# A change to a kernel

A Trainium2 kernel in Tile. Each change is traced through the code before it is run; then its result is given, and at the end why.

## The inputs

From the reference program:

~~~python
D_MODEL = 1024
BATCH = 1
SEQ = 512
DEPTH = 1
CHUNK = 64
LEFT_CHUNKS = 8
HEAD_DIM = 64
N_HEADS_A = 8
N_HEADS_B = 8
WIDTH_A = N_HEADS_A * HEAD_DIM
WIDTH_B = N_HEADS_B * HEAD_DIM
MAX_REL = 128
N_REL = 2 * MAX_REL + 1
QUERY_BLOCK = 128
D_FF = 2816
CONV_WIDTH = 3
IN_WIDTH = 3 * WIDTH_A + 3 * WIDTH_B + 2 * D_MODEL
EPS = 1e-6
kernel_name = "hybrid_chunked_stickbreaking_convglu_block"
_drawn_inputs = setup_inputs
def setup_inputs(seed: int = 0) -> dict:
    key = jax.random.key(seed)
    ks = jax.random.split(key, 16)
    f32 = jnp.float32
    nrm = lambda k, shape, scale: jax.random.normal(k, shape, f32) * scale
    return {
        "x": nrm(ks[0], (BATCH, SEQ, D_MODEL), 1.0),
        "norm1_g": 1.0 + nrm(ks[1], (DEPTH, D_MODEL), 0.02),
        "w_in": nrm(ks[2], (DEPTH, D_MODEL, IN_WIDTH), D_MODEL ** -0.5),
        "q_norm_g": 1.0 + nrm(ks[3], (DEPTH, HEAD_DIM), 0.02),
        "k_norm_g": 1.0 + nrm(ks[4], (DEPTH, HEAD_DIM), 0.02),
        "rel_bias": nrm(ks[5], (DEPTH, N_HEADS_A, N_REL), 0.2),
        "w_branch_a": nrm(ks[6], (DEPTH, WIDTH_A, D_MODEL), WIDTH_A ** -0.5),
        "w_branch_b": nrm(ks[7], (DEPTH, WIDTH_B, D_MODEL), WIDTH_B ** -0.5),
        "w_out": nrm(ks[8], (DEPTH, D_MODEL, D_MODEL), D_MODEL ** -0.5),
        "norm2_g": 1.0 + nrm(ks[9], (DEPTH, D_MODEL), 0.02),
        "w_ffn_up": nrm(ks[10], (DEPTH, D_MODEL, 2 * D_FF), D_MODEL ** -0.5),
        "ffn_conv_w": nrm(ks[11], (DEPTH, CONV_WIDTH, 2 * D_FF), CONV_WIDTH ** -0.5),
        "ffn_conv_b": nrm(ks[12], (DEPTH, 2 * D_FF), 0.01),
        "w_ffn_down": nrm(ks[13], (DEPTH, D_FF, D_MODEL), D_FF ** -0.5),
    }
def setup_inputs(seed=0):
    import zlib
    import numpy as np
    out = dict(_drawn_inputs(seed))
    spreads = {}
    factors = {'norm1_g': 5.496,
     'q_norm_g': 8.0,
     'k_norm_g': 8.0,
     'rel_bias': 4.946,
     'norm2_g': 3.915,
     'ffn_conv_b': 8.0}
    for name, (base, spread) in spreads.items():
        noise = np.random.default_rng([zlib.crc32(name.encode()), seed]).standard_normal(out[name].shape)
        drawn = base * np.exp(spread * noise) if base else spread * noise
        out[name] = __import__('jax').numpy.asarray(drawn.astype(out[name].dtype))
    for name, factor in factors.items():
        out[name] = (out[name] * factor).astype(out[name].dtype)
    return out
~~~

## The kernel

This version passes the check below.

~~~python
from contextlib import ExitStack
import concourse.bass as bass
import concourse.tile as tile
from concourse import mybir
from concourse.masks import make_identity
from concourse._compat import with_exitstack
F32 = mybir.dt.float32
F32R = mybir.dt.float32r
AF = mybir.ActivationFunctionType
ALU = mybir.AluOpType
AX = mybir.AxisListType
PSUM = bass.MemoryType.PSUM
P = 128
S = 512
D = 1024
NT = S // P
NK = D // P
DFF = 2816
NF = DFF // P
DH = 64
EPS = 1e-6
NEG = -3.0e38
R_G1 = 0
R_G2 = 8
R_QG = 16
R_KG = 17
R_CW = 18
R_CB = R_CW + 3 * 2 * NF
N_ROWS = R_CB + 2 * NF
HALF_ROWS = N_ROWS // 2
@with_exitstack
def block_kernel(ctx: ExitStack, tc: tile.TileContext, x, params, rbx, w_in,
                 w_ba, w_bb, w_out, w_up, w_down, out):
    nc = tc.nc
    V, A, G, PE, SP = nc.vector, nc.scalar, nc.gpsimd, nc.tensor, nc.sync
    wp = ctx.enter_context(tc.tile_pool(name="wp", bufs=2))
    cp = ctx.enter_context(tc.tile_pool(name="cp", bufs=1))
    A.preload_act_table_set("exp_and_others")
    WARM = 3
    ident = cp.tile([P, P], F32, tag="ident", name="ident")
    make_identity(nc, ident)
    par = cp.tile([P, N_ROWS], F32, tag="par", name="par")
    nhalf = cp.tile([P, 8], F32, tag="nhalf", name="nhalf")
    G.memset(nhalf, -0.5)
    qg8 = cp.tile([P, 1], F32, tag="qg8", name="qg8")
    reset = cp.tile([P, S], F32, tag="reset", name="reset")
    G.memset(reset, 0.0)
    G.affine_select(reset, reset, pattern=[[-1, S]], compare_op=ALU.is_gt, fill=1.0,
                    base=S - P - 1, channel_multiplier=1)
    def rstd_of(ss, n, width, name):
        r = cp.tile([P, 8], F32, tag="rs", name=name, bufs=4)
        V.tensor_scalar(r[:, :n], ss, 1.0 / width, EPS, op0=ALU.mult, op1=ALU.add)
        G.tensor_tensor(r[:, :n], r[:, :n], nhalf[:, :n], op=ALU.pow)
        return r
    w0 = w_in[0]
    def win_cols(c0):
        return [(slice(0, 256), w0[:, c0:c0 + 256].rearrange("(k p) c -> p k c", p=P))]
    def win_pair(p):
        return [(slice(0, 128), w0[:, 1536 + P * p:1664 + P * p].rearrange("(k p) c -> p k c", p=P)),
                (slice(128, 256), w0[:, 2048 + P * p:2176 + P * p].rearrange("(k p) c -> p k c", p=P))]
    def wup_pair(j):
        wu = w_up[0]
        return [(slice(0, 128), wu[:, P * j:P * j + P].rearrange("(k p) c -> p k c", p=P)),
                (slice(128, 256), wu[:, DFF + P * j:DFF + P * j + P].rearrange("(k p) c -> p k c", p=P))]
    def branch_half(w, i):
        return [(slice(0, 512), w[0][:, 512 * i:512 * i + 512].rearrange("(k p) c -> p k c", p=P))]
    def rows_pair(w, i):
        return [(slice(0, 1024), w[0][256 * i:256 * i + 256, :].rearrange("(k p) c -> p k c", p=P))]
    chunks = {}
    order = []
    def add(key, kn, views):
        chunks[key] = (kn, views)
        order.append(key)
    fill_order = ["qA0", "kA0", "vA0", "qA1", "kA1", "vA1", "gA0", "vB0", "gA1", "qkB0", "gA2", "qkB1",
                  "gA3", "vB1", "yA0", "qkB2", "yA1", "qkB3"]
    cols = {"qA": 0, "kA": 512, "vA": 1024, "vB": 2560, "gA": 3072}
    for key in fill_order:
        i = int(key[-1])
        if key.startswith("qkB"):
            add(key, 8, win_pair(i))
        elif key.startswith("yA"):
            add(key, 4, branch_half(w_ba, i))
        else:
            add(key, 8, win_cols(cols[key[:2]] + 256 * i))
    for i in range(4):
        add(f"gB{i}", 8, win_cols(4096 + 256 * i))
    for i in range(2):
        add(f"yB{i}", 4, branch_half(w_bb, i))
    for i in range(4):
        add(f"wo{i}", 2, rows_pair(w_out, i))
    for j in range(NF):
        add(f"up{j}", 8, wup_pair(j))
    for j in range(NF // 2):
        add(f"dn{j}", 2, rows_pair(w_down, j))
    raws, splits = {}, {}
    def load(i):
        if i < len(order):
            for _ in load_parts(i, 1):
                pass
    def load_parts(i, parts):
        key = order[i]
        kn, views = chunks[key]
        raw = wp.tile([P, 2048], F32, tag="raw", name=f"raw_{key}")
        r3 = raw.rearrange("p (k c) -> p k c", k=kn)
        n = kn // parts
        for j in range(parts):
            for sl, ap in views:
                SP.dma_start(r3[:, j * n:(j + 1) * n, sl], ap[:, j * n:(j + 1) * n, :])
            raws[i] = raw
            yield
    def split_gen(i, pieces):
        if i >= len(order):
            return
        key = order[i]
        kn, _ = chunks[key]
        raw = raws.pop(i)
        hi = wp.tile([P, 2048], F32R, tag="whi", name=f"whi_{key}")
        lo = wp.tile([P, 2048], F32R, tag="wlo", name=f"wlo_{key}")
        splits[key] = (hi.rearrange("p (k c) -> p k c", k=kn), lo.rearrange("p (k c) -> p k c", k=kn))
        w = 2048 // pieces
        for j in range(pieces):
            sl = slice(j * w, (j + 1) * w)
            A.copy(hi[:, sl], raw[:, sl])
            E = G if i < 3 and (i > 0 or j % 2) else V
            E.tensor_tensor(lo[:, sl], raw[:, sl], hi[:, sl].bitcast(F32), op=ALU.subtract)
            if j == pieces - 1:
                load(i + 2)
            yield
    pos = {k: i for i, k in enumerate(order)}
    def run_chunk(key, body, pieces=4):
        sp = split_gen(pos[key] + 1, pieces)
        hi, lo = splits.pop(key)
        for _ in body(hi, lo):
            next(sp, None)
            yield
        for _ in sp:
            pass
    def mm3(ps, sh, sl, mh, ml, first, last):
        PE.matmul(ps, sh, mh, start=first, stop=False)
        PE.matmul(ps, sh, ml, start=False, stop=False)
        PE.matmul(ps, sl, mh, start=False, stop=last)
    hth = cp.tile([P, NK, S], F32R, tag="hth", name="hth")
    htl = cp.tile([P, NK, S], F32R, tag="htl", name="htl")
    xs = cp.tile([P, NT, D], F32, tag="xs", name="xs")
    gb = cp.tile([P, D], F32, tag="gb", name="gb")
    ap_ctx = ExitStack()
    def apool(name):
        return ap_ctx.enter_context(tc.tile_pool(name=name, bufs=1))
    pool_v, pool_st, pool_qn, pool_pt, pool_wk, pool_o = [
        apool(n) for n in ("pv", "pst", "pqn", "ppt", "pwk", "po")]
    ps_ctx = ExitStack()
    pp = ps_ctx.enter_context(tc.tile_pool(name="pp", bufs=1, space=PSUM))
    def ptile(tag, bufs, name):
        return pp.tile([P, S], F32, tag=tag, name=name, bufs=bufs)
    NSC = 2
    SC = lambda n: ptile("sc", NSC, n)
    TR = lambda n: ptile("tr", 2, n)
    PV = lambda n: ptile("pv", 1, n)
    MM = lambda n: ptile("mm", 5 - NSC, n)
    def load_x(t):
        SP.dma_start(xs[:, t, :], x[0, t * P:(t + 1) * P, :])
    grow = pool_pt.tile([1, D], F32, tag="ptl", name="grow", bufs=2)
    prow = pool_o.tile([HALF_ROWS, 2, P], F32, tag="of", name="prow")
    SP.dma_start(grow, params[R_G1:R_G1 + 8, :].rearrange("r c -> (r c)").unsqueeze(0))
    load_x(0)
    first = load_parts(0, 2)
    next(first)
    load_x(1)
    next(first)
    for t in range(2, NT):
        load_x(t)
    load(1)
    for i in range(2):
        SP.dma_start(prow[:, i, :], params[i * HALF_ROWS:(i + 1) * HALF_ROWS, :])
    warm = pool_pt.tile([P, 1280], F32R, tag="pth", name="warm", bufs=2)
    V.memset(warm[:, 0:512].bitcast(F32), 0.0)
    pw = MM("warm")
    for i in range(WARM):
        PE.matmul(pw, warm[:, 0:P], warm[:, 0:512], start=True, stop=True)
    ones = pool_o.tile([1, P], F32, tag="oh", name="ones", bufs=4)
    V.memset(ones, 1.0)
    g1 = []
    for i in range(2):
        ps = SC(f"g1b{i}")
        PE.matmul(ps, ones, grow[:, i * 512:(i + 1) * 512], start=True, stop=True)
        g1.append(ps)
    def norm_T(src, xn, gain, t, psum, nm):
        ss = cp.tile([P, 1], F32, tag="ss", name=f"ss_{nm}{t}", bufs=4)
        dump = pool_st.tile([P, D], F32, tag="skh", name=f"dump_{nm}{t}", bufs=2)
        A.activation(dump, src, AF.Square, accum_out=ss)
        rs = rstd_of(ss, 1, D, f"rs_{nm}{t}")
        for b in range(2):
            cs = slice(b * 512, (b + 1) * 512)
            V.scalar_tensor_tensor(xn[:, cs], src[:, cs], rs[:, 0:1], gain[b], op0=ALU.mult, op1=ALU.mult)
            ps = psum(f"tp_{nm}{t}{b}")
            for k in range(4):
                PE.transpose(ps[:, k * P:(k + 1) * P], xn[:, (4 * b + k) * P:(4 * b + k + 1) * P], ident)
            p3 = ps.rearrange("p (k q) -> p k q", k=4)
            hv = hth[:, 4 * b:4 * b + 4, t * P:(t + 1) * P]
            A.copy(hv, p3)
            V.tensor_tensor(htl[:, 4 * b:4 * b + 4, t * P:(t + 1) * P], p3, hv.bitcast(F32), op=ALU.subtract)
    sp0 = split_gen(0, 4)
    for t in range(NT):
        xn = pool_qn.tile([P, D], F32, tag=("qn", "kn")[t % 2], name=f"xn1{t}")
        norm_T(xs[:, t, :], xn, g1, t, TR, "n1")
        if t == 0:
            for _ in sp0:
                pass
    kg = par[:, R_KG:R_KG + 1]
    for i in range(2):
        ps = TR(f"parT{i}")
        PE.transpose(ps[:, :HALF_ROWS], prow[:, i, :], ident[:HALF_ROWS, :HALF_ROWS])
        A.copy(par[:, i * HALF_ROWS:(i + 1) * HALF_ROWS], ps[:, :HALF_ROWS])
    V.tensor_scalar_mul(qg8, par[:, R_QG:R_QG + 1], 0.125)
    vts, qns, kns, stk = {}, {}, {}, {}
    def tok_groups(hi, lo, name, evac):
        for tp in range(2):
            ps = MM(f"{name}_{tp}")
            for j in range(2):
                t = 2 * tp + j
                o = ps[:, j * 256:(j + 1) * 256]
                for k in range(NK):
                    ts_ = slice(t * P, (t + 1) * P)
                    mm3(o, hth[:, k, ts_], htl[:, k, ts_], hi[:, k, :], lo[:, k, :], k == 0, k == NK - 1)
                if j == 1:
                    evac(tp, ps)
                yield
    def v_body(key):
        def body(hi, lo):
            vt = pool_v.tile([P, NT, 4, P], F32R, tag="v", name=f"v_{key}", bufs=2)
            vts[key] = vt
            def evac(tp, ps):
                p4 = ps.rearrange("p (t h d) -> p t h d", t=2, h=4)
                dst = vt[:, 2 * tp:2 * tp + 2]
                A.copy(dst[:, :, :, 0:DH], p4)
                V.tensor_tensor(dst[:, :, :, DH:P], p4, dst[:, :, :, 0:DH].bitcast(F32), op=ALU.subtract)
            yield from tok_groups(hi, lo, key, evac)
        return body
    def qk_body(key, store):
        def body(hi, lo):
            qn = pool_qn.tile([P, NT, 256], F32, tag="qn" if key[0] == "q" else "kn", name=f"n_{key}")
            store[key] = qn
            def evac(tp, ps):
                sq = pool_wk.tile([P, S], F32, tag="wa", name=f"sq_{key}{tp}", bufs=4)
                A.activation(sq, ps, AF.Square)
                ss = cp.tile([P, 8], F32, tag="ss8", name=f"ss_{key}{tp}", bufs=2)
                V.reduce_sum(ss, sq.rearrange("p (h d) -> p h d", d=DH), axis=AX.X)
                rs = rstd_of(ss, 8, DH, f"rs_{key}{tp}")
                V.tensor_tensor(qn[:, 2 * tp:2 * tp + 2, :].rearrange("p t (h d) -> p (t h) d", d=DH),
                                ps.rearrange("p (h d) -> p h d", d=DH),
                                rs.unsqueeze(2).to_broadcast([P, 8, DH]), op=ALU.mult)
            yield from tok_groups(hi, lo, key, evac)
        return body
    def stack_tiles(name):
        q = pool_st.tile([P, 2, S], F32R, tag="sq", name=f"sq_{name}", bufs=2)
        kh = pool_st.tile([P, 2, S], F32R, tag="skh", name=f"skh_{name}", bufs=2)
        kl = pool_st.tile([P, S], F32R, tag="skl", name=f"skl_{name}", bufs=2)
        stk[name] = (q, kh, kl)
        return q, kh, kl
    LO, HI = slice(0, 64), slice(64, 128)
    def stack_q(q, ps, scale):
        sc = lambda sl: scale if isinstance(scale, float) else scale[sl]
        for h, (own, oth) in enumerate(((LO, HI), (HI, LO))):
            A.activation(q[own, h, :], ps[own, :], AF.Copy, scale=sc(own))
            V.scalar_tensor_tensor(q[oth, h, :], ps[own, :], sc(own), q[own, h, :].bitcast(F32),
                                   op0=ALU.mult, op1=ALU.subtract)
    def stack_k(kh, kl, ps, scale):
        sc = lambda sl: scale if isinstance(scale, float) else scale[sl]
        for h, (own, oth) in enumerate(((LO, HI), (HI, LO))):
            A.activation(kh[own, h, :], ps[own, :], AF.Copy, scale=sc(own))
            V.scalar_tensor_tensor(kl[own, :], ps[own, :], sc(own), kh[own, h, :].bitcast(F32),
                                   op0=ALU.mult, op1=ALU.subtract)
            A.activation(kh[oth, h, :], ps[own, :], AF.Copy, scale=sc(own))
    def a_stack(half, i):
        name = f"A{2 * half + i}"
        q, kh, kl = stack_tiles(name)
        for src, which in ((qns[f"qA{half}"], 0), (kns[f"kA{half}"], 1)):
            ps = TR(f"qkT_{name}{which}")
            for t in range(NT):
                PE.transpose(ps[:, t * P:(t + 1) * P], src[:, t, i * P:(i + 1) * P], ident)
            if which == 0:
                stack_q(q, ps, qg8)
            else:
                stack_k(kh, kl, ps, kg)
    def feat_groups(hi, lo, name, n, kn, mh, ml, evac):
        for j in range(n):
            ps = MM(f"{name}_{j}")
            for k in range(kn):
                cs = slice(j * P, (j + 1) * P)
                mm3(ps, hi[:, k, cs], lo[:, k, cs], mh(k), ml(k), k == 0, k == kn - 1)
                if kn == 8 and k == 3:
                    yield
            evac(j, ps)
            yield
    hT_h = lambda k: hth[:, k, :]
    hT_l = lambda k: htl[:, k, :]
    def qkb_body(p):
        def body(hi, lo):
            q, kh, kl = stack_tiles(f"B{p}")
            def evac(j, ps):
                if j == 0:
                    stack_q(q, ps, 0.125)
                else:
                    stack_k(kh, kl, ps, 1.0)
            yield from feat_groups(hi, lo, f"qkB{p}", 2, NK, hT_h, hT_l, evac)
        return body
    mix = {}
    ots = {"A": [], "B": []}
    def gA_body(i):
        def body(hi, lo):
            if i == 0:
                mix["t"] = cp.tile([P, NK, S], F32, tag="xs", name="mixA")
            m = mix["t"]
            def evac(j, ps):
                A.copy(m[:, 2 * i + j, :], ps)
            yield from feat_groups(hi, lo, f"gA{i}", 2, NK, hT_h, hT_l, evac)
        return body
    def yA_body(i):
        def body(hi, lo):
            m = mix["t"]
            o = ots["A"]
            if i == 0:
                for f in range(0, NK, 2):
                    behind(A.activation(m[:, f:f + 2, :], m[:, f:f + 2, :], AF.Sigmoid), a_exps)
            def evac(j, ps):
                f = 4 * i + j
                V.tensor_tensor(m[:, f, :], ps, m[:, f, :], op=ALU.mult)
            yield from feat_groups(hi, lo, f"yA{i}", 4, 4, lambda k: o[k][0], lambda k: o[k][1], evac)
        return body
    gbs = {}
    def gB_body(i):
        def body(hi, lo):
            def evac(j, ps):
                if i < 2 and j == 0:
                    gbs["t"] = pool_qn.tile([P, 2, S], F32, tag=("qn", "kn")[i], name=f"gb{i}")
                if i < 2:
                    g = gbs["t"][:, j, :]
                else:
                    tag, bufs = (("tt", 2), ("wa", 4))[i - 2]
                    g = pool_wk.tile([P, S], F32, tag=tag, name=f"gb{i}{j}", bufs=bufs)
                b_sigs.append(A.activation(g, ps, AF.Sigmoid))
                gbs[2 * i + j] = g
            yield from feat_groups(hi, lo, f"gB{i}", 2, NK, hT_h, hT_l, evac)
        return body
    def fill_body(key):
        i = int(key[-1])
        if key.startswith("qkB"):
            return qkb_body(i)
        if key[0] == "v":
            return v_body(key)
        if key[0] in "qk":
            return qk_body(key, qns if key[0] == "q" else kns)
        return {"gA": gA_body, "yA": yA_body, "gB": gB_body}[key[:2]](i)
    fills = [(k, fill_body(k)) for k in order[1:order.index("yB0")]]
    done = set()
    def fill_gen():
        for key, body in fills:
            yield from ((key, None) for _ in run_chunk(key, body))
            done.add(key)
    fg = fill_gen()
    def fill_until(key):
        while key not in done:
            if next(fg, None) is None:
                break
    def head_state(br, h):
        return stk[f"{br}{h // 2}"], h % 2
    tts = {}
    def bias_tile(h):
        tt = pool_wk.tile([P, S], F32, tag="tt", name=f"tt{h}", bufs=2)
        src = bass.AP(rbx.tensor, h * 639, [[1, P], [1, S]])
        SP.dma_start(tt, src)
        G.memset(tt[0:64, 0:64], NEG)
        tts[h] = tt
    def qk(br, h, t):
        (q, kh, kl), i = head_state(br, h)
        n = (t + 1) * P
        own = (LO, HI)[i]
        ps = SC(f"s_{br}{h}{t}")
        ts_ = slice(t * P, (t + 1) * P)
        PE.matmul(ps[:, :n], q[:, i, ts_], kh[:, i, 0:n], start=True, stop=False)
        PE.matmul(ps[:, :n], q[own, i, ts_], kl[own, 0:n], start=False, stop=True)
        return ps
    def soft_a(h, t, ps):
        n = (t + 1) * P
        s = pool_wk.tile([P, S], F32, tag="wa", name=f"sA{h}{t}", bufs=4)
        st = cp.tile([P, 4], F32, tag="st", name=f"st{h}{t}", bufs=4)
        V.tensor_tensor_reduce(out=s[:, :n], in0=ps[:, :n], in1=tts[h][:, n - 1::-1], scale=1.0,
                               scalar=NEG, op0=ALU.add, op1=ALU.max, accum_out=st[:, 0:1])
        V.tensor_scalar_mul(st[:, 1:2], st[:, 0:1], -1.0)
        e = pool_wk.tile([P, S], F32, tag="wb", name=f"eA{h}{t}", bufs=4)
        a_exps.append(A.activation(e[:, :n], s[:, :n], AF.Exp, bias=st[:, 1:2], accum_out=st[:, 2:3]))
        del a_exps[:-4]
        V.reciprocal(st[:, 3:4], st[:, 2:3])
        V.tensor_scalar(e[:, :n], e[:, :n], st[:, 3:4], None, op0=ALU.mult)
        return e
    a_exps, b_sigs = [], []
    def behind(ins, others):
        for o in others:
            tc.add_manual_dep(ins.ins, o.ins.name, mybir.DependencyInfo(
                mybir.DependencyClass.NoSync, mybir.DependencyReason.DATA), reason="table order")
        return ins
    def soft_b(h, t, ps):
        n = (t + 1) * P
        a = pool_wk.tile([P, S], F32, tag="wa", name=f"aB{h}{t}", bufs=4)
        b = pool_wk.tile([P, S], F32, tag="wb", name=f"bB{h}{t}", bufs=4)
        ins = A.activation(a[:, :n], ps[:, :n], AF.Sigmoid, scale=-1.0)
        if h < 2:
            behind(ins, a_exps)
        A.activation(b[:, :n], ps[:, :n], AF.Sigmoid)
        ar = a[:, 1:n][:, ::-1]
        V.tensor_tensor_scan(ar, ar, reset[:, S - n:S - 1][:, ::-1], 1.0, op0=ALU.mult, op1=ALU.max)
        V.tensor_tensor(b[:, :n - 1], b[:, :n - 1], a[:, 1:n], op=ALU.mult)
        G.affine_select(b[:, n - P:n], b[:, n - P:n], pattern=[[-1, P]], compare_op=ALU.is_gt,
                        fill=0.0, base=0, channel_multiplier=1)
        return b
    OFF = {0: 0, 1: 512 - 128, 3: 896 - 384, 2: 1024 - 256}
    pts = {}
    def trans(br, h, t, e):
        if t == 0:
            pts[br, h] = (pool_pt.tile([P, 1280], F32R, tag="pth", name=f"pth_{br}{h}", bufs=2),
                          pool_pt.tile([P, 1280], F32R, tag="ptl", name=f"ptl_{br}{h}", bufs=2))
        ph, pl = pts[br, h]
        ps = TR(f"pT_{br}{h}{t}")
        for k in range(t + 1):
            PE.transpose(ps[:, k * P:(k + 1) * P], e[:, k * P:(k + 1) * P], ident)
        parts = [(0, t + 1)] if t < 3 else [(0, 3), (3, 4)]
        for k0, k1 in parts:
            o = OFF[k0] + t * P
            src = ps[:, k0 * P:k1 * P]
            n = k1 - k0
            def view(tl):
                if n == 1:
                    return tl[:, o:o + P]
                return bass.AP(tl.tensor, tl.offset + o, [list(tl.ap[0]), [384, n], [1, P]])
            if n > 1:
                src = src.rearrange("p (k q) -> p k q", q=P)
            A.copy(view(ph), src)
            V.tensor_tensor(view(pl), src, view(ph).bitcast(F32), op=ALU.subtract)
    def pv(br, h):
        ph, pl = pts.pop((br, h))
        vt = vts[f"v{br}{h // 4}"]
        ps = PV(f"pv_{br}{h}")
        for k in range(NT):
            o, n = OFF[k] + k * P, S - k * P
            for j, src in enumerate((ph, pl)):
                PE.matmul(ps[:, k * P:], vt[:, k, h % 4, :], src[:, o:o + n],
                          start=(k == 0 and j == 0), stop=(k == NT - 1 and j == 1))
        i = h % 2
        if i == 0:
            pv.o = pool_o.tile([P, S], F32, tag="of", name=f"of_{br}{h}", bufs=1)
        tmp = pool_wk.tile([P, S], F32, tag="wb", name=f"ot_{br}{h}", bufs=4)
        own, oth = ((LO, HI), (HI, LO))[i]
        A.copy(tmp[own, :], ps[oth, :])
        V.tensor_tensor(pv.o[own, :], ps[own, :], tmp[own, :], op=ALU.add)
        if i == 1:
            oh = pool_o.tile([P, S], F32R, tag="oh", name=f"oh_{br}{h}", bufs=4)
            ol = pool_o.tile([P, S], F32R, tag="ol", name=f"ol_{br}{h}", bufs=4)
            A.copy(oh, pv.o)
            V.tensor_tensor(ol, pv.o, oh.bitcast(F32), op=ALU.subtract)
            ots[br].append((oh, ol))
    steps = [("A", h, t) for h in range(8) for t in range(NT)] + \
            [("B", h, t) for h in range(8) for t in range(NT)]
    need = {("A", 0): "kA0", ("A", 4): "kA1", ("B", 0): "qkB0", ("B", 2): "qkB1",
            ("B", 4): "qkB2", ("B", 6): "qkB3"}
    need_v = {("A", 0): "vA0", ("A", 4): "vA1", ("B", 0): "vB0", ("B", 4): "vB1"}
    g0 = run_chunk("qA0", qk_body("qA0", qns))
    load(1) if 1 not in raws and "kA0" not in splits else None
    for _ in g0:
        pass
    fill_until("kA0")
    SP.dma_start(gb, params[R_G2:R_G2 + 8, :].rearrange("r c -> (r c)").unsqueeze(0).to_broadcast([P, D]))
    n_groups = 4 * (len(fills) - 1)
    LA = 3
    HP = 100
    emitted = 0
    pend = []
    def start_step(idx):
        br, h, t = steps[idx]
        if t == 0:
            if (br, h) in need:
                fill_until(need[br, h])
            if br == "A":
                if h % 4 == 0:
                    a_stack(h // 4, 0)
                    a_stack(h // 4, 1)
                bias_tile(h)
        with tc.high_priority(HP):
            ps = qk(br, h, t)
            e = soft_a(h, t, ps) if br == "A" else soft_b(h, t, ps)
        pend.append((br, h, t, e))
    for s in range(LA):
        start_step(s)
    for s in range(len(steps)):
        if s + LA < len(steps):
            start_step(s + LA)
        target = n_groups * (s + 1) / (len(steps) + 3)
        while emitted < target:
            next(fg, None)
            emitted += 1
        br, h, t, e = pend.pop(0)
        with tc.high_priority(HP):
            trans(br, h, t, e)
        if t == NT - 1:
            if (br, h) in need_v:
                fill_until(need_v[br, h])
            with tc.high_priority(HP):
                pv(br, h)
    for _ in fg:
        pass
    mxs, mxt = [], {}
    def yB_body(i):
        def body(hi, lo):
            o = ots["B"]
            m = mix["t"]
            def evac(j, ps):
                f = 4 * i + j
                g = gbs[f]
                V.tensor_tensor(g, ps, g, op=ALU.mult)
                V.tensor_tensor(m[:, f, :], g, m[:, f, :], op=ALU.add)
                if f % 4 == 0:
                    mxt["h"] = pool_v.tile([P, 4, S], F32R, tag="v", name=f"mh{f}", bufs=2)
                if f % 2 == 0:
                    mxt["l"] = pool_pt.tile([P, 2, S], F32R, tag=("pth", "ptl")[f // 2 % 2], name=f"ml{f}", bufs=2)
                mh, ml = mxt["h"][:, f % 4, :], mxt["l"][:, f % 2, :]
                A.copy(mh, m[:, f, :])
                V.tensor_tensor(ml, m[:, f, :], mh.bitcast(F32), op=ALU.subtract)
                mxs.append((mh, ml))
            yield from feat_groups(hi, lo, f"yB{i}", 4, 4, lambda k: o[k][0], lambda k: o[k][1], evac)
        return body
    for i in range(2):
        for _ in run_chunk(f"yB{i}", yB_body(i)):
            pass
    ps_ctx.close()
    fps = ctx.enter_context(tc.tile_pool(name="fps", bufs=4, space=PSUM))
    BANK = lambda n, i: fps.tile([P, S], F32, tag=f"b{i % 2}", name=n)
    behind(A.preload_act_table_set("silu_and_others"), b_sigs)
    x2 = cp.tile([P, NT, D], F32, tag="xs", name="x2")
    for t in range(NT):
        SP.dma_start(x2[:, t, :], x[0, t * P:(t + 1) * P, :])
    def rows_group(prefix, banks, src, n, fin, c, t, hi, lo):
        for hf in range(2):
            if c == 0:
                banks[t, hf] = BANK(f"{prefix}_{t}{hf}", t // 2)
            ps = banks[t, hf]
            for kk in range(2):
                sh, sl = src[2 * c + kk]
                ts_, cs = slice(t * P, (t + 1) * P), slice(hf * 512, (hf + 1) * 512)
                mm3(ps, sh[:, ts_], sl[:, ts_], hi[:, kk, cs], lo[:, kk, cs],
                    c == 0 and kk == 0, c == n - 1 and kk == 1)
            if c == n - 1:
                fin(t, hf, ps)
            yield
    def rows_product(prefix, n, src, fin):
        banks = {}
        def body(c):
            def b(hi, lo):
                for t in range(NT):
                    yield from rows_group(prefix, banks, src, n, fin, c, t, hi, lo)
            return b
        for c in range(n):
            for _ in run_chunk(f"{prefix}{c}", body(c)):
                pass
    def fin_out(t, hf, ps):
        cs = slice(hf * 512, (hf + 1) * 512)
        V.tensor_tensor(x2[:, t, cs], ps, x2[:, t, cs], op=ALU.add)
        if hf == 1:
            xn = (pool_qn if t < 2 else pool_st).tile([P, D], F32, tag=("qn", "kn", "sq", "sq")[t],
                                                      name=f"xn2{t}", bufs=1 if t < 2 else 2)
            norm_T(x2[:, t, :], xn, (gb[:, 0:512], gb[:, 512:1024]), t, lambda n: BANK(n, t // 2), "n2")
    banks = {}
    last = {}
    def wo_body(c):
        def body(hi, lo):
            last[c] = (hi, lo)
            for cc, tt in ([(c, range(NT))] if c < 2 else [(c, (0, 1))] if c == 2 else
                           [(3, (0, 1)), (2, (2, 3)), (3, (2, 3))]):
                for t in tt:
                    yield from rows_group("wo", banks, mxs, 4, fin_out, cc, t, *last[cc])
                if cc == 2 and c == 3:
                    yield "split"
        return body
    for c in range(3):
        for _ in run_chunk(f"wo{c}", wo_body(c)):
            pass
    hi, lo = splits.pop("wo3")
    sp = iter(())
    for y in wo_body(3)(hi, lo):
        if y == "split":
            sp = split_gen(pos["up0"], 4)
        next(sp, None)
    for _ in sp:
        pass
    ap_ctx.close()
    fp = ctx.enter_context(tc.tile_pool(name="fp", bufs=1))
    acts = []
    def conv(ps, tile_idx, tag):
        c = fp.tile([P, S], F32, tag=tag, name=f"cv{tile_idx}", bufs=2)
        cw = lambda j: par[:, R_CW + 2 * NF * j + tile_idx:R_CW + 2 * NF * j + tile_idx + 1]
        A.activation(c, ps, AF.Identity, scale=cw(2), bias=par[:, R_CB + tile_idx:R_CB + tile_idx + 1])
        V.scalar_tensor_tensor(c[:, 1:], ps[:, 0:S - 1], cw(1), c[:, 1:], op0=ALU.mult, op1=ALU.add)
        V.scalar_tensor_tensor(c[:, 2:], ps[:, 0:S - 2], cw(0), c[:, 2:], op0=ALU.mult, op1=ALU.add)
        return c
    def up_mm(ps, hi, lo, o, c0, c1):
        for k in range(NK):
            mm3(ps[:, c0:c1], hi[:, k, o:o + P], lo[:, k, o:o + P],
                hth[:, k, c0:c1], htl[:, k, c0:c1], k == 0, k == NK - 1)
            if k == 3:
                yield
        yield
    def up_fin(j, pg, pu, g=None):
        if g is None:
            g = conv(pg, j, "cg")
            A.activation(g, g, AF.Silu)
        u = conv(pu, NF + j, "cu")
        V.tensor_tensor(u, g, u, op=ALU.mult)
        ah = fp.tile([P, S], F32R, tag="acth", name=f"ah{j}", bufs=NF)
        al = fp.tile([P, S], F32R, tag="actl", name=f"al{j}", bufs=NF)
        A.copy(ah, u)
        V.tensor_tensor(al, u, ah.bitcast(F32), op=ALU.subtract)
        acts.append((ah, al))
    def up_body(j):
        def body(hi, lo):
            pg, pu = BANK(f"pg{j}", j - 1), BANK(f"pu{j}", j - 1)
            yield from up_mm(pg, hi, lo, 0, 0, S)
            g = conv(pg, j, "cg")
            A.activation(g, g, AF.Silu)
            yield from up_mm(pu, hi, lo, P, 0, S)
            up_fin(j, pg, pu, g)
        return body
    halves = []
    def up_first(j):
        def body(hi, lo):
            pg, pu = BANK(f"pg{j}", 0), BANK(f"pu{j}", 0)
            halves.append((hi, lo, pg, pu))
            yield from up_mm(pg, hi, lo, 0, 0, 256)
            yield from up_mm(pu, hi, lo, P, 0, 256)
            if j == 1:
                for i, (h, l, g, u) in enumerate(halves):
                    yield from up_mm(g, h, l, 0, 256, S)
                    yield from up_mm(u, h, l, P, 256, S)
                    up_fin(i, g, u)
        return body
    for j in range(NF):
        for _ in run_chunk(f"up{j}", up_first(j) if j < 2 else up_body(j), pieces=4 if j < 2 else 2):
            pass
    def fin_down(t, hf, ps):
        cs = slice(hf * 512, (hf + 1) * 512)
        V.tensor_tensor(x2[:, t, cs], ps, x2[:, t, cs], op=ALU.add)
        SP.dma_start(out[0, t * P:(t + 1) * P, cs], x2[:, t, cs])
    rows_product("dn", NF // 2, acts, fin_down)
def _layout(inputs):
    import numpy as np
    f = {k: np.ascontiguousarray(np.asarray(v)) for k, v in inputs.items()}
    g = f["q_norm_g"][0]
    k = f["k_norm_g"][0]
    params = np.concatenate([
        f["norm1_g"].reshape(8, P), f["norm2_g"].reshape(8, P),
        np.concatenate([g, g])[None], np.concatenate([k, k])[None],
        f["ffn_conv_w"].reshape(3 * 2 * NF, P), f["ffn_conv_b"].reshape(2 * NF, P)], axis=0)
    idx = np.clip(np.arange(639) - 127, -128, 128) + 128
    rbx = f["rel_bias"][0][:, idx]
    arrays = {"x": f["x"], "params": params, "rbx": rbx, "w_in": f["w_in"],
              "w_ba": f["w_branch_a"], "w_bb": f["w_branch_b"], "w_out": f["w_out"],
              "w_up": f["w_ffn_up"], "w_down": f["w_ffn_down"]}
    return {n: np.ascontiguousarray(a) for n, a in arrays.items()}
def kernel(**inputs):
    import concourse.bacc as bacc
    from concourse.bass_utils import run_bass_kernel_spmd
    arrays = _layout(inputs)
    nc = bacc.Bacc("TRN2", target_bir_lowering=False, num_devices=1)
    args = [nc.dram_tensor(f"in_{n}", a.shape, mybir.dt.from_np(a.dtype), kind="ExternalInput").ap()
            for n, a in arrays.items()]
    out = nc.dram_tensor("out", (1, S, D), F32, kind="ExternalOutput").ap()
    with tile.TileContext(nc, schedule_with_timeline_sim=True) as tc:
        block_kernel(tc, *args, out)
    r = run_bass_kernel_spmd(nc, [{f"in_{n}": a for n, a in arrays.items()}], core_ids=[0])
    return r.results[0]["out"]
~~~

## The check

Each version is built for the chip and then run in the instruction-level simulator with its race detector on. The run must end, and the outputs must be finite and agree with the reference within bounds. A version can fail by a data race, a semaphore race, a deadlock, NaN or inf, wrong values, a read of memory that it has not written, or a refusal by the build. The simulator fills memory that was never written with NaN and refuses most reads of bytes that still belong to an earlier tile. Tile gives a tile its slot at its first write; tiles of one tag take their slots in the order in which the code first writes them, while other ready work may be reordered; a deadlock over slots is found when the kernel is built.

## Change 1, to the kernel above

~~~diff
--- before.py
+++ after.py
@@ -20,26 +20,45 @@
 DH = 64
 EPS = 1e-6
 NEG = -3.0e38
-R_G1 = 0
-R_G2 = 8
-R_QG = 16
-R_KG = 17
-R_CW = 18
-R_CB = R_CW + 3 * 2 * NF
-N_ROWS = R_CB + 2 * NF
-HALF_ROWS = N_ROWS // 2
+C_G1 = 0
+C_QG = 8
+C_KG = 9
+C_CW = 10
+C_CB = C_CW + 3 * 2 * NF
+N_PAR = C_CB + 2 * NF
+def _chunks():
+    cols = {"qA": 0, "kA": 512, "vA": 1024, "vB": 2560, "gA": 3072, "gB": 4096}
+    keys = ["qA0", "kA0", "vA0", "qA1", "kA1", "vA1", "gA0", "vB0", "gA1", "qkB0", "gA2", "qkB1",
+            "gA3", "vB1", "yA0", "qkB2", "yA1", "qkB3", "gB0", "gB1", "gB2", "gB3", "yB0", "yB1"]
+    res = []
+    for key in keys:
+        i = int(key[-1])
+        if key.startswith("qkB"):
+            res.append((key, NK, [("w_in", 0, 1536 + P * i, P), ("w_in", 0, 2048 + P * i, P)]))
+        elif key[0] == "y":
+            res.append((key, 4, [("w_branch_a" if key[1] == "A" else "w_branch_b", 0, 512 * i, 512)]))
+        else:
+            res.append((key, NK, [("w_in", 0, cols[key[:2]] + 256 * i, 256)]))
+    for i in range(4):
+        res.append((f"wo{i}", 2, [("w_out", 256 * i, 0, D)]))
+    for j in range(NF):
+        res.append((f"up{j}", NK, [("w_ffn_up", 0, P * j, P), ("w_ffn_up", 0, DFF + P * j, P)]))
+    for j in range(NF // 2):
+        res.append((f"dn{j}", 2, [("w_ffn_down", 256 * j, 0, D)]))
+    return res
+CHUNKS = _chunks()
 @with_exitstack
-def block_kernel(ctx: ExitStack, tc: tile.TileContext, x, params, rbx, w_in,
-                 w_ba, w_bb, w_out, w_up, w_down, out):
+def block_kernel(ctx: ExitStack, tc: tile.TileContext, x, xt, params, g2, rbx, wts, out):
     nc = tc.nc
     V, A, G, PE, SP = nc.vector, nc.scalar, nc.gpsimd, nc.tensor, nc.sync
     wp = ctx.enter_context(tc.tile_pool(name="wp", bufs=2))
     cp = ctx.enter_context(tc.tile_pool(name="cp", bufs=1))
+    par = cp.tile([P, N_PAR], F32, tag="par", name="par")
+    A.dma_start(par, params)
     A.preload_act_table_set("exp_and_others")
-    WARM = 3
+    WARM = 8
     ident = cp.tile([P, P], F32, tag="ident", name="ident")
     make_identity(nc, ident)
-    par = cp.tile([P, N_ROWS], F32, tag="par", name="par")
     nhalf = cp.tile([P, 8], F32, tag="nhalf", name="nhalf")
     G.memset(nhalf, -0.5)
     qg8 = cp.tile([P, 1], F32, tag="qg8", name="qg8")
@@ -52,67 +71,21 @@
         V.tensor_scalar(r[:, :n], ss, 1.0 / width, EPS, op0=ALU.mult, op1=ALU.add)
         G.tensor_tensor(r[:, :n], r[:, :n], nhalf[:, :n], op=ALU.pow)
         return r
-    w0 = w_in[0]
-    def win_cols(c0):
-        return [(slice(0, 256), w0[:, c0:c0 + 256].rearrange("(k p) c -> p k c", p=P))]
-    def win_pair(p):
-        return [(slice(0, 128), w0[:, 1536 + P * p:1664 + P * p].rearrange("(k p) c -> p k c", p=P)),
-                (slice(128, 256), w0[:, 2048 + P * p:2176 + P * p].rearrange("(k p) c -> p k c", p=P))]
-    def wup_pair(j):
-        wu = w_up[0]
-        return [(slice(0, 128), wu[:, P * j:P * j + P].rearrange("(k p) c -> p k c", p=P)),
-                (slice(128, 256), wu[:, DFF + P * j:DFF + P * j + P].rearrange("(k p) c -> p k c", p=P))]
-    def branch_half(w, i):
-        return [(slice(0, 512), w[0][:, 512 * i:512 * i + 512].rearrange("(k p) c -> p k c", p=P))]
-    def rows_pair(w, i):
-        return [(slice(0, 1024), w[0][256 * i:256 * i + 256, :].rearrange("(k p) c -> p k c", p=P))]
-    chunks = {}
-    order = []
-    def add(key, kn, views):
-        chunks[key] = (kn, views)
-        order.append(key)
-    fill_order = ["qA0", "kA0", "vA0", "qA1", "kA1", "vA1", "gA0", "vB0", "gA1", "qkB0", "gA2", "qkB1",
-                  "gA3", "vB1", "yA0", "qkB2", "yA1", "qkB3"]
-    cols = {"qA": 0, "kA": 512, "vA": 1024, "vB": 2560, "gA": 3072}
-    for key in fill_order:
-        i = int(key[-1])
-        if key.startswith("qkB"):
-            add(key, 8, win_pair(i))
-        elif key.startswith("yA"):
-            add(key, 4, branch_half(w_ba, i))
-        else:
-            add(key, 8, win_cols(cols[key[:2]] + 256 * i))
-    for i in range(4):
-        add(f"gB{i}", 8, win_cols(4096 + 256 * i))
-    for i in range(2):
-        add(f"yB{i}", 4, branch_half(w_bb, i))
-    for i in range(4):
-        add(f"wo{i}", 2, rows_pair(w_out, i))
-    for j in range(NF):
-        add(f"up{j}", 8, wup_pair(j))
-    for j in range(NF // 2):
-        add(f"dn{j}", 2, rows_pair(w_down, j))
+    order = [key for key, _, _ in CHUNKS]
     raws, splits = {}, {}
-    def load(i):
-        if i < len(order):
-            for _ in load_parts(i, 1):
-                pass
-    def load_parts(i, parts):
-        key = order[i]
-        kn, views = chunks[key]
-        raw = wp.tile([P, 2048], F32, tag="raw", name=f"raw_{key}")
-        r3 = raw.rearrange("p (k c) -> p k c", k=kn)
-        n = kn // parts
+    def load(i, parts=1):
+        if i >= len(order):
+            return
+        if i not in raws:
+            raws[i] = wp.tile([P, 2048], F32, tag="raw", name=f"raw_{order[i]}")
+        n = 2048 // parts
         for j in range(parts):
-            for sl, ap in views:
-                SP.dma_start(r3[:, j * n:(j + 1) * n, sl], ap[:, j * n:(j + 1) * n, :])
-            raws[i] = raw
-            yield
+            SP.dma_start(raws[i][:, j * n:(j + 1) * n], wts[i, :, j * n:(j + 1) * n])
     def split_gen(i, pieces):
         if i >= len(order):
             return
         key = order[i]
-        kn, _ = chunks[key]
+        kn = CHUNKS[i][1]
         raw = raws.pop(i)
         hi = wp.tile([P, 2048], F32R, tag="whi", name=f"whi_{key}")
         lo = wp.tile([P, 2048], F32R, tag="wlo", name=f"wlo_{key}")
@@ -142,7 +115,6 @@
     hth = cp.tile([P, NK, S], F32R, tag="hth", name="hth")
     htl = cp.tile([P, NK, S], F32R, tag="htl", name="htl")
     xs = cp.tile([P, NT, D], F32, tag="xs", name="xs")
-    gb = cp.tile([P, D], F32, tag="gb", name="gb")
     ap_ctx = ExitStack()
     def apool(name):
         return ap_ctx.enter_context(tc.tile_pool(name=name, bufs=1))
@@ -157,33 +129,31 @@
     TR = lambda n: ptile("tr", 2, n)
     PV = lambda n: ptile("pv", 1, n)
     MM = lambda n: ptile("mm", 5 - NSC, n)
+    def load_xt(t, h=None):
+        sl = slice(0, D) if h is None else slice(512 * h, 512 * h + 512)
+        SP.dma_start(xs[:, t, sl], xt[t, :, sl])
+    xtok = [pool_pt.tile([P, 1280], F32, tag=("pth", "ptl")[t % 2], name=f"xtok{t}", bufs=2)[:, 0:D]
+            for t in range(NT)]
     def load_x(t):
-        SP.dma_start(xs[:, t, :], x[0, t * P:(t + 1) * P, :])
-    grow = pool_pt.tile([1, D], F32, tag="ptl", name="grow", bufs=2)
-    prow = pool_o.tile([HALF_ROWS, 2, P], F32, tag="of", name="prow")
-    SP.dma_start(grow, params[R_G1:R_G1 + 8, :].rearrange("r c -> (r c)").unsqueeze(0))
-    load_x(0)
-    first = load_parts(0, 2)
-    next(first)
-    load_x(1)
-    next(first)
-    for t in range(2, NT):
+        SP.dma_start(xtok[t], x[0, t * P:(t + 1) * P, :])
+    raws[0] = wp.tile([P, 2048], F32, tag="raw", name="raw_first")
+    def load_q(j):
+        SP.dma_start(raws[0][:, j * 512:(j + 1) * 512], wts[0, :, j * 512:(j + 1) * 512])
+    load_xt(0, 0)
+    load_q(0)
+    load_xt(0, 1)
+    for j in range(1, 4):
+        load_q(j)
+    for t in range(1, NT):
+        load_xt(t)
+    load(1, 2)
+    for t in range(NT):
         load_x(t)
-    load(1)
-    for i in range(2):
-        SP.dma_start(prow[:, i, :], params[i * HALF_ROWS:(i + 1) * HALF_ROWS, :])
-    warm = pool_pt.tile([P, 1280], F32R, tag="pth", name="warm", bufs=2)
-    V.memset(warm[:, 0:512].bitcast(F32), 0.0)
-    pw = MM("warm")
+    warm = pool_o.tile([P, S], F32R, tag="oh", name="warm", bufs=4)
+    V.memset(warm.bitcast(F32), 0.0)
+    pw = TR("warm")
     for i in range(WARM):
-        PE.matmul(pw, warm[:, 0:P], warm[:, 0:512], start=True, stop=True)
-    ones = pool_o.tile([1, P], F32, tag="oh", name="ones", bufs=4)
-    V.memset(ones, 1.0)
-    g1 = []
-    for i in range(2):
-        ps = SC(f"g1b{i}")
-        PE.matmul(ps, ones, grow[:, i * 512:(i + 1) * 512], start=True, stop=True)
-        g1.append(ps)
+        PE.matmul(pw, warm[:, 0:P], warm, start=True, stop=True)
     def norm_T(src, xn, gain, t, psum, nm):
         ss = cp.tile([P, 1], F32, tag="ss", name=f"ss_{nm}{t}", bufs=4)
         dump = pool_st.tile([P, D], F32, tag="skh", name=f"dump_{nm}{t}", bufs=2)
@@ -199,23 +169,47 @@
             hv = hth[:, 4 * b:4 * b + 4, t * P:(t + 1) * P]
             A.copy(hv, p3)
             V.tensor_tensor(htl[:, 4 * b:4 * b + 4, t * P:(t + 1) * P], p3, hv.bitcast(F32), op=ALU.subtract)
+    g1 = par[:, C_G1:C_G1 + NK]
+    def xt_split(t, k0, k1, E):
+        n = k1 - k0
+        src = xs[:, t, :].rearrange("p (k q) -> p k q", k=NK)[:, k0:k1, :]
+        E.tensor_tensor(src, src, g1[:, k0:k1].unsqueeze(2).to_broadcast([P, n, P]), op=ALU.mult)
+        hv = hth[:, k0:k1, t * P:(t + 1) * P]
+        A.copy(hv, src)
+        V.tensor_tensor(htl[:, k0:k1, t * P:(t + 1) * P], src, hv.bitcast(F32), op=ALU.subtract)
     sp0 = split_gen(0, 4)
-    for t in range(NT):
-        xn = pool_qn.tile([P, D], F32, tag=("qn", "kn")[t % 2], name=f"xn1{t}")
-        norm_T(xs[:, t, :], xn, g1, t, TR, "n1")
-        if t == 0:
-            for _ in sp0:
-                pass
-    kg = par[:, R_KG:R_KG + 1]
-    for i in range(2):
-        ps = TR(f"parT{i}")
-        PE.transpose(ps[:, :HALF_ROWS], prow[:, i, :], ident[:HALF_ROWS, :HALF_ROWS])
-        A.copy(par[:, i * HALF_ROWS:(i + 1) * HALF_ROWS], ps[:, :HALF_ROWS])
-    V.tensor_scalar_mul(qg8, par[:, R_QG:R_QG + 1], 0.125)
+    xt_split(0, 0, 4, V)
+    next(sp0)
+    xt_split(0, 4, 8, V)
+    for _ in sp0:
+        pass
+    for t in range(1, NT):
+        xt_split(t, 0, 8, V if t < 2 else G)
+    cols = cp.tile([P, 3, NT], F32, tag="cols", name="cols")
+    rstd, nrstd, epsq = (cols[:, i, :] for i in range(3))
+    def norm1(t):
+        c = slice(t, t + 1)
+        ss = cp.tile([P, 1], F32, tag="ss", name=f"ss1{t}", bufs=4)
+        dump = pool_st.tile([P, D], F32, tag="skh", name=f"dump1{t}", bufs=2)
+        A.activation(dump, xtok[t], AF.Square, accum_out=ss)
+        V.tensor_scalar(ss, ss, 1.0 / D, EPS, op0=ALU.mult, op1=ALU.add)
+        G.tensor_tensor(rstd[:, c], ss, nhalf[:, 0:1], op=ALU.pow)
+        V.tensor_scalar_mul(epsq[:, c], ss, EPS)
+        V.tensor_scalar_mul(nrstd[:, c], rstd[:, c], -1.0)
+    def norm1_row():
+        ps = PV("rrow")
+        for t in range(NT):
+            PE.matmul(ps[:, t * P:(t + 1) * P], rstd[:, t:t + 1].to_broadcast([P, P]), ident,
+                      start=True, stop=True)
+        r = cp.tile([P, D], F32, tag="gb", name="rrow")
+        A.copy(r[:, 0:S], ps)
+        return r[:, 0:S]
+    kg = par[:, C_KG:C_KG + 1]
+    V.tensor_scalar_mul(qg8, par[:, C_QG:C_QG + 1], 0.125)
     vts, qns, kns, stk = {}, {}, {}, {}
     def tok_groups(hi, lo, name, evac):
         for tp in range(2):
-            ps = MM(f"{name}_{tp}")
+            ps = (SC if name == "kA0" else MM)(f"{name}_{tp}")
             for j in range(2):
                 t = 2 * tp + j
                 o = ps[:, j * 256:(j + 1) * 256]
@@ -231,9 +225,12 @@
             vts[key] = vt
             def evac(tp, ps):
                 p4 = ps.rearrange("p (t h d) -> p t h d", t=2, h=4)
-                dst = vt[:, 2 * tp:2 * tp + 2]
-                A.copy(dst[:, :, :, 0:DH], p4)
-                V.tensor_tensor(dst[:, :, :, DH:P], p4, dst[:, :, :, 0:DH].bitcast(F32), op=ALU.subtract)
+                for j in range(2):
+                    t = 2 * tp + j
+                    hv = vt[:, t, :, 0:DH]
+                    A.activation(hv, p4[:, j], AF.Copy, scale=rstd[:, t:t + 1])
+                    V.scalar_tensor_tensor(vt[:, t, :, DH:P], p4[:, j], rstd[:, t:t + 1], hv.bitcast(F32),
+                                           op0=ALU.mult, op1=ALU.subtract)
             yield from tok_groups(hi, lo, key, evac)
         return body
     def qk_body(key, store):
@@ -245,7 +242,11 @@
                 A.activation(sq, ps, AF.Square)
                 ss = cp.tile([P, 8], F32, tag="ss8", name=f"ss_{key}{tp}", bufs=2)
                 V.reduce_sum(ss, sq.rearrange("p (h d) -> p h d", d=DH), axis=AX.X)
-                rs = rstd_of(ss, 8, DH, f"rs_{key}{tp}")
+                rs = cp.tile([P, 8], F32, tag="rs", name=f"rs_{key}{tp}", bufs=4)
+                V.scalar_tensor_tensor(rs.rearrange("p (t h) -> p t h", t=2), ss.rearrange("p (t h) -> p t h", t=2),
+                                       1.0 / DH, epsq[:, 2 * tp:2 * tp + 2].unsqueeze(2).to_broadcast([P, 2, 4]),
+                                       op0=ALU.mult, op1=ALU.add)
+                G.tensor_tensor(rs, rs, nhalf, op=ALU.pow)
                 V.tensor_tensor(qn[:, 2 * tp:2 * tp + 2, :].rearrange("p t (h d) -> p (t h) d", d=DH),
                                 ps.rearrange("p (h d) -> p h d", d=DH),
                                 rs.unsqueeze(2).to_broadcast([P, 8, DH]), op=ALU.mult)
@@ -301,7 +302,9 @@
                 if j == 0:
                     stack_q(q, ps, 0.125)
                 else:
-                    stack_k(kh, kl, ps, 1.0)
+                    kf = pool_wk.tile([P, S], F32, tag="wa", name=f"kf{p}", bufs=4)
+                    V.tensor_tensor(kf, ps, rrow, op=ALU.mult)
+                    stack_k(kh, kl, kf, 1.0)
             yield from feat_groups(hi, lo, f"qkB{p}", 2, NK, hT_h, hT_l, evac)
         return body
     mix = {}
@@ -312,7 +315,7 @@
                 mix["t"] = cp.tile([P, NK, S], F32, tag="xs", name="mixA")
             m = mix["t"]
             def evac(j, ps):
-                A.copy(m[:, 2 * i + j, :], ps)
+                V.tensor_tensor(m[:, 2 * i + j, :], ps, rrow, op=ALU.mult)
             yield from feat_groups(hi, lo, f"gA{i}", 2, NK, hT_h, hT_l, evac)
         return body
     def yA_body(i):
@@ -338,7 +341,8 @@
                 else:
                     tag, bufs = (("tt", 2), ("wa", 4))[i - 2]
                     g = pool_wk.tile([P, S], F32, tag=tag, name=f"gb{i}{j}", bufs=bufs)
-                b_sigs.append(A.activation(g, ps, AF.Sigmoid))
+                V.tensor_tensor(g, ps, rrow, op=ALU.mult)
+                b_sigs.append(A.activation(g, g, AF.Sigmoid))
                 gbs[2 * i + j] = g
             yield from feat_groups(hi, lo, f"gB{i}", 2, NK, hT_h, hT_l, evac)
         return body
@@ -403,10 +407,10 @@
         n = (t + 1) * P
         a = pool_wk.tile([P, S], F32, tag="wa", name=f"aB{h}{t}", bufs=4)
         b = pool_wk.tile([P, S], F32, tag="wb", name=f"bB{h}{t}", bufs=4)
-        ins = A.activation(a[:, :n], ps[:, :n], AF.Sigmoid, scale=-1.0)
+        ins = A.activation(a[:, :n], ps[:, :n], AF.Sigmoid, scale=nrstd[:, t:t + 1])
         if h < 2:
             behind(ins, a_exps)
-        A.activation(b[:, :n], ps[:, :n], AF.Sigmoid)
+        A.activation(b[:, :n], ps[:, :n], AF.Sigmoid, scale=rstd[:, t:t + 1])
         ar = a[:, 1:n][:, ::-1]
         V.tensor_tensor_scan(ar, ar, reset[:, S - n:S - 1][:, ::-1], 1.0, op0=ALU.mult, op1=ALU.max)
         V.tensor_tensor(b[:, :n - 1], b[:, :n - 1], a[:, 1:n], op=ALU.mult)
@@ -463,12 +467,12 @@
     need = {("A", 0): "kA0", ("A", 4): "kA1", ("B", 0): "qkB0", ("B", 2): "qkB1",
             ("B", 4): "qkB2", ("B", 6): "qkB3"}
     need_v = {("A", 0): "vA0", ("A", 4): "vA1", ("B", 0): "vB0", ("B", 4): "vB1"}
-    g0 = run_chunk("qA0", qk_body("qA0", qns))
-    load(1) if 1 not in raws and "kA0" not in splits else None
-    for _ in g0:
+    for _ in run_chunk("qA0", qk_body("qA0", qns)):
         pass
+    for t in range(NT):
+        norm1(t)
+    rrow = norm1_row()
     fill_until("kA0")
-    SP.dma_start(gb, params[R_G2:R_G2 + 8, :].rearrange("r c -> (r c)").unsqueeze(0).to_broadcast([P, D]))
     n_groups = 4 * (len(fills) - 1)
     LA = 3
     HP = 100
@@ -534,6 +538,8 @@
     fps = ctx.enter_context(tc.tile_pool(name="fps", bufs=4, space=PSUM))
     BANK = lambda n, i: fps.tile([P, S], F32, tag=f"b{i % 2}", name=n)
     behind(A.preload_act_table_set("silu_and_others"), b_sigs)
+    gb = cp.tile([P, D], F32, tag="gb", name="gb")
+    SP.dma_start(gb, g2.to_broadcast([P, D]))
     x2 = cp.tile([P, NT, D], F32, tag="xs", name="x2")
     for t in range(NT):
         SP.dma_start(x2[:, t, :], x[0, t * P:(t + 1) * P, :])
@@ -595,8 +601,8 @@
     acts = []
     def conv(ps, tile_idx, tag):
         c = fp.tile([P, S], F32, tag=tag, name=f"cv{tile_idx}", bufs=2)
-        cw = lambda j: par[:, R_CW + 2 * NF * j + tile_idx:R_CW + 2 * NF * j + tile_idx + 1]
-        A.activation(c, ps, AF.Identity, scale=cw(2), bias=par[:, R_CB + tile_idx:R_CB + tile_idx + 1])
+        cw = lambda j: par[:, C_CW + 2 * NF * j + tile_idx:C_CW + 2 * NF * j + tile_idx + 1]
+        A.activation(c, ps, AF.Identity, scale=cw(2), bias=par[:, C_CB + tile_idx:C_CB + tile_idx + 1])
         V.scalar_tensor_tensor(c[:, 1:], ps[:, 0:S - 1], cw(1), c[:, 1:], op0=ALU.mult, op1=ALU.add)
         V.scalar_tensor_tensor(c[:, 2:], ps[:, 0:S - 2], cw(0), c[:, 2:], op0=ALU.mult, op1=ALU.add)
         return c
@@ -650,18 +656,22 @@
     rows_product("dn", NF // 2, acts, fin_down)
 def _layout(inputs):
     import numpy as np
-    f = {k: np.ascontiguousarray(np.asarray(v)) for k, v in inputs.items()}
+    f = {k: np.asarray(v) for k, v in inputs.items()}
+    x = f["x"]
     g = f["q_norm_g"][0]
     k = f["k_norm_g"][0]
     params = np.concatenate([
-        f["norm1_g"].reshape(8, P), f["norm2_g"].reshape(8, P),
-        np.concatenate([g, g])[None], np.concatenate([k, k])[None],
-        f["ffn_conv_w"].reshape(3 * 2 * NF, P), f["ffn_conv_b"].reshape(2 * NF, P)], axis=0)
+        f["norm1_g"].reshape(NK, P), np.concatenate([g, g])[None], np.concatenate([k, k])[None],
+        f["ffn_conv_w"].reshape(3 * 2 * NF, P), f["ffn_conv_b"].reshape(2 * NF, P)], axis=0).T
     idx = np.clip(np.arange(639) - 127, -128, 128) + 128
     rbx = f["rel_bias"][0][:, idx]
-    arrays = {"x": f["x"], "params": params, "rbx": rbx, "w_in": f["w_in"],
-              "w_ba": f["w_branch_a"], "w_bb": f["w_branch_b"], "w_out": f["w_out"],
-              "w_up": f["w_ffn_up"], "w_down": f["w_ffn_down"]}
+    wts = np.empty((len(CHUNKS), P, 2048), np.float32)
+    for i, (_, kn, parts) in enumerate(CHUNKS):
+        views = [f[name][0][r0:r0 + kn * P, c0:c0 + n] for name, r0, c0, n in parts]
+        w = views[0] if len(views) == 1 else np.concatenate(views, axis=1)
+        wts[i] = w.reshape(kn, P, 2048 // kn).transpose(1, 0, 2).reshape(P, 2048)
+    arrays = {"x": x, "xt": x[0].reshape(NT, P, NK, P).transpose(0, 3, 2, 1).reshape(NT, P, D),
+              "params": params, "g2": f["norm2_g"], "rbx": rbx, "wts": wts}
     return {n: np.ascontiguousarray(a) for n, a in arrays.items()}
 def kernel(**inputs):
     import concourse.bacc as bacc
~~~

### Trace

1. The diff, hunk by hunk.
 - Constants and `_chunks()`: the chunk table moves to module level, and `R_*` becomes `C_*`.
 - Signature: `x, xt, params, g2, rbx, wts` are the inputs. `par` is `[P, N_PAR]`, loaded by `A.dma_start`. `WARM` is 8.
 - `load`: one contiguous view of `wts[i]` into tag `raw`.
 - `gb`: moved late, into tag `gb`, which `rrow` uses first.
 - Prologue: `xtok` in tags `pth`/`ptl`, `xt` into `xs`, `warm` in tag `oh`, with its PSUM in tag `tr`.
 - `xt_split`, `cols` (`rstd`, `nrstd`, `epsq`), `norm1` and `norm1_row` are new. `kA0` uses tag `sc`.
 - Evacuations of v, qk, qkB, gA and gB, and the sigmoids in `soft_b`, take the deferred scale.
 - Driver: `qA0` runs, then `norm1(t)` for four t, then `norm1_row`, then `fill_until("kA0")`.
 - Host: `_layout` packs `wts`, `xt` and the transposed `params`.

2. Does the parameter table agree with its indices? The rows are 8 + 1 + 1 + 3·44 + 44 = 186. `C_CW`=10, `C_CB`=142, `N_PAR`=186. `.T` gives [128, 186], made contiguous by the return line, and row r becomes column r. `par[p, k]` = gain[128k+p]. Closed.

3. Do the weights land as before? For `qA0`, kn=8, the view is 1024×256, and `reshape(8,128,256).transpose(1,0,2)` gives [p, k, c] flattened to 2048. For `qkB0`, two 128-column views are concatenated to 256 columns. For `yA0`, kn=4 and c=512. For `wo0`, kn=2 and c=1024. These match `hi.rearrange("p (k c) -> p k c", k=kn)`. The key order matches the old one, gB0 to gB3 and yB0, yB1 included.

4. Are raw slots sound? `raws[0]` takes slot 0 with four DMAs of 512 columns, and `load(1, 2)` takes slot 1 with two of 1024. `split_gen(0,4)` pops 0 and at j=3 issues `load(2)`, whose tile waits for the last read of raw 0. That read precedes it in the code, so no cycle arises. `run_chunk("qA0")` pops `raws[1]`, which exists. The last index has `load(i+2)` return at `i >= len(order)`.

5. Does `xt` hold the transposed layout? `x[0].reshape(4,128,8,128)` has axes t, q, k, p, and transpose (0,3,2,1) gives t, p, k, q. `xs[p, t, k*128+q]` = x[128t+q, 128k+p]. `xt_split(0,0,4,V)` multiplies by `g1[:,0:4]` broadcast over q, then writes `hth[:,0:4,0:128]` and `htl`. The second call covers k 4 to 8, and t=1 to 3 cover the rest. `xs` is fully loaded: two halves for t=0, whole rows otherwise. GpSimd touches only SBUF here. `hth` is h without the row factor rstd.

6. PSUM banks: sc 2, tr 2, pv 1, mm 3, eight in all. `kA0` takes two `sc` tiles before any score tile. `warm` takes a `tr` tile that nothing reads, and `pv` tag serves `rrow` before the first `pv`. No tag exceeds its slots.

7. Are the early tiles in `pth`/`ptl` released? `xtok0` and `xtok2` take both `pth` slots, `xtok1` and `xtok3` both `ptl` slots. Their only reader is the Square in `norm1`, emitted before `pth_A0`. The order works. The `warm` tile in `oh` is 512 columns, the size of later `oh` tiles.

8. The algebra of the q normalisation. With raw q, the normalised value is raw·(ss/64 + EPS/rstd²)^-0.5, and 1/rstd² = ms+EPS. `V.tensor_scalar_mul(epsq[:, c], ss, EPS)` after `ss` became ms+EPS is exactly that. The broadcast to [P, 2, 4] matches (t h). The formula is right, provided `epsq` exists when it is read.

9. Who writes `epsq` before its first read? The tile `cols` is created with no memset. The only writers are in `norm1`: `G.tensor_tensor(rstd[:, c], ...)`, `V.tensor_scalar_mul(epsq[:, c], ss, EPS)` and `nrstd`. The only call of `norm1` is in the driver:
 `for _ in run_chunk("qA0", qk_body("qA0", qns)): pass`
 then `for t in range(NT): norm1(t)`.
 Running `run_chunk("qA0")` by hand: tp=0, j=0 emits 24 matmuls and yields. j=1 emits 24 more and calls `evac(0, ps)`. That evac emits `V.scalar_tensor_tensor(rs..., 1.0 / DH, epsq[:, 0:2]...)`. At this moment no instruction has written any byte of `cols`. For tp=1, `epsq[:, 2:4]` is read, also unwritten. The loop finishes before `norm1(0)` is traced.

10. Could the scheduler place `norm1` first and so rescue the read? Dependencies are tracked from the access history in traced order. The read of `epsq` comes first, so the later write is a write-after-read and must follow it. Priorities cannot reverse that edge. Besides, a tile gets its slot at its first write, so `cols` has none when this read is traced. The read is of memory never written on every schedule. Deferred binding does not help either, since the evac body executes while the generator is consumed.

11. Remaining places, briefly. `rrow` is a closure name bound before `fill_until("kA0")`; `qA0` does not use it, and gA and qkB come later. `norm1_row`: out[m, n] = Σp rstd[p]·ident[p, n] = rstd[n], the same in every partition, four column blocks. In v, `rstd[:, t:t+1]` is written by then. For branch B, k is scaled by `rrow` and q's factor arrives as the sigmoid's `scale=rstd` and `nrstd`, which agrees with the original. `kf` lies in SBUF and `stack_k` reads `ps[own]` with `kh[own]`, the same start quadrant. `gb` takes over tag `gb` after the last gB evac read `rrow`, and its DMA waits for that release.

12. Weighing. The packing, slots, banks and algebra all hold. The one fault is the driver order: the `qA0` evacuation reads `epsq` before `norm1` is traced, and nothing else fills `cols`. It is certain on every schedule and comes very early. If it were only seen as data, the NaN fill would spread through `rs` into `qn`, but the unwritten read itself comes first. The forecast is a failure by a read of memory never written.

Verdict before the run: it reads memory that it has not written, or goes out of bounds (chance of passing: 3 in 100).

### Result

The version read memory that it had not written, or went out of bounds.

~~~text
RuntimeError: Attempt to read data for sbuf tensor cols_160 (id: 24) accessed memory that's uninitialized
~~~

## Trying a fix

Step 9 found this fault: `cols_160` in the message is the tile `cols`, whose `epsq` part the `qA0` evacuation reads before any `norm1`. A repair must trace all four `norm1(t)` ahead of `run_chunk("qA0", ...)`; moving the loop supplies that and keeps the deferred scale.

~~~diff
--- before.py
+++ after.py
@@ -468,8 +468,8 @@
             ("B", 4): "qkB2", ("B", 6): "qkB3"}
     need_v = {("A", 0): "vA0", ("A", 4): "vA1", ("B", 0): "vB0", ("B", 4): "vB1"}
+    for t in range(NT):
+        norm1(t)
     for _ in run_chunk("qA0", qk_body("qA0", qns)):
         pass
-    for t in range(NT):
-        norm1(t)
     rrow = norm1_row()
     fill_until("kA0")
~~~

Each `norm1(t)` needs only `xtok[t]`, `nhalf` and small tiles, so it can precede `qA0`; both evacuations then depend on written `epsq` columns. No tile or bank is added, and the four `xtok` tiles fill exactly the four `pth`/`ptl` slots. What remains is a fault hidden by the early stop, chiefly in the broadcast stationary operand of `norm1_row` or the deferred scales. Those agree on reading, so a pass is likely. Chance of passing: 85 in 100.

The patched version passed the check.

The run confirms that the moved loop removes the unwritten read; the patched version was not run on a chip. It is a cure. It gives up the change's placing of `norm1` behind qA0 in program order.

"must trace all four" is too strict: `epsq[:, 0:2]` and `[:, 2:4]` each need writing only before their own evacuation, so pairs between steps of the qA0 generator would serve. "needs only" omits `dump`, `[P, D]` in tag `skh`.

## Why change 1 failed

The deciding rule is that most reads, this one included, must follow a write of the same bytes through the same tile in traced order; it comes from the check, the message and Tile's dependency tracking, which can only order a later write behind the read. The old kernel was protected by `rstd_of`, where EPS is an immediate.

A chip would be harmed too (not run): by the code, leftover SBUF bytes would enter `rs` and scale the qA0 queries used by heads 0 to 3 of branch A.

The trace in hindsight. The forecast was right, and steps 9 and 10 decided it: the generator run by hand in step 9, the dependency argument in step 10. Step 10's remark on the slot carries less weight, since the message reports an uninitialized read on a named sbuf tensor. Recounted, 186 parameter columns, `C_CB`=142 and eight PSUM banks hold. The pass of the patched version supports steps 2 to 8 and 11 in the simulator, since it differs from the failing version in the driver order alone; it settles nothing about the chip. No second fault showed.

To carry over. When a change puts a value into a tile that a closure or generator reads, find the driver call that first runs the closure and check that the tile's writer is called before that read, not merely defined before it.
